# A change to a kernel

A Trainium2 kernel in raw Bass. Each change is traced through the code before it is run; then its result is given, and at the end why.

## The inputs

From the reference program:

~~~python
D_MODEL = 1024
BATCH = 1
SEQ = 1024
DEPTH = 1
HEAD_DIM = 64
D_ATTN = D_MODEL // 2
N_HEADS = D_ATTN // HEAD_DIM
DILATED_GROUPS = ((128, 1), (512, 4), (2048, 16))
N_GROUPS = len(DILATED_GROUPS)
N_QKV = 3 * N_GROUPS * N_HEADS * HEAD_DIM
D_HYENA = D_MODEL // 2
HYENA_ORDER = 2
FILTER_EMB = 33
FILTER_WIDTH = 64
DECAY_TARGET = 1e-2
FAST_DECAY_PCT = 0.3
SLOW_DECAY_PCT = 1.5
N_IN = N_QKV + D_ATTN + 3 * D_HYENA + D_HYENA + 2 * D_MODEL
DEEPNORM_ALPHA = (2 * DEPTH) ** 0.25
DEEPNORM_BETA = (8 * DEPTH) ** -0.25
LN_EPS = 1e-5
D_MIX = D_MODEL
SSM_WIDTH = D_MIX // 2
SSM_GROUP = 16
SSM_GROUPS = SSM_WIDTH // SSM_GROUP
SSM_STATE = 64
MLA_HEADS = 4
QK_NOPE = 128
QK_ROPE = 64
QK_DIM = QK_NOPE + QK_ROPE
V_HEAD = 128
MLA_WIDTH = MLA_HEADS * V_HEAD
Q_LORA = 256
KV_LORA = 128
PLE_DIM = 256
ROPE_THETA = 10000.0
Q_BLOCK = 128
RMS_EPS = 1e-6
DT_MIN = 1e-3
DT_MAX = 1e-1
MAX_POS_OFFSET = 4096
DEEPNORM_ALPHA_2 = (2 * DEPTH) ** 0.25
D_IN = sum(IN_SPLITS)
def setup_inputs(seed=0):
    out = dict(first_inputs(seed))
    for name, value in second_inputs(seed + 1).items():
        if name != "x":
            out[name + "_2"] = value
    return out
def setup_inputs(seed=0):
    import zlib
    import numpy as np
    out = dict(_drawn_inputs(seed))
    spreads = {}
    factors = {'b_ada': 4.304,
     'b_in': 5.459,
     'conv_b': 4.704,
     'filt_bias': 3.695,
     'b_out': 8.0,
     'ln_b': 5.656,
     'ln_emb_b_2': 2.901,
     'a_re_2': 64.0,
     'a_im_2': 64.0,
     'log_dt_2': 64.0,
     'b_re_2': 64.0,
     'b_im_2': 64.0,
     'c_re_2': 64.0,
     'c_im_2': 64.0,
     'w_glu_2': 7.655,
     'b_glu_2': 64.0,
     'q_norm_g_2': 8.0,
     'kv_norm_g_2': 8.0,
     'ln_b_2': 2.841}
    for name, (base, spread) in spreads.items():
        noise = np.random.default_rng([zlib.crc32(name.encode()), seed]).standard_normal(out[name].shape)
        drawn = base * np.exp(spread * noise) if base else spread * noise
        out[name] = __import__('jax').numpy.asarray(drawn.astype(out[name].dtype))
    for name, factor in factors.items():
        out[name] = (out[name] * factor).astype(out[name].dtype)
    return out
~~~

## The kernel

This version passes the check below. Parts that the changes do not touch are left out, as marked.

~~~python
import math
from contextlib import ExitStack
from dataclasses import dataclass
from typing import Callable
import numpy as np
import concourse.bass as bass
from concourse import mybir
fp32 = mybir.dt.float32
fp32r = mybir.dt.float32r
i32 = mybir.dt.int32
ALU = mybir.AluOpType
ACT = mybir.ActivationFunctionType
AX = mybir.AxisListType
P = 128
ARENA = 53200
S = 1024
D = 1024
KT = D // P
NT = S // P
# ... lines 20 to 88 left out
class Kernel:
# ... lines 90 to 94 left out
        self.PS = self.ctx.enter_context(nc.psum_tensor("banks", [P, 8, 512], fp32))
# ... lines 96 to 104 left out
    def at(self, off, *dims):
        assert off + int(np.prod(dims)) <= ARENA, (off, dims)
        return self.shaped(self.A[:, off:off + int(np.prod(dims))], dims)
    def part(self, name, off, *dims):
        n = int(np.prod(dims))
        assert off + n <= ARENA, (off, n)
        t = self.nc.alloc_sbuf_tensor_at(name, [P, n], fp32r, offset=self.base + 4 * off)
        return self.shaped(t[:, :], dims)
# ... lines 113 to 128 left out
def split_product(nc, out, lhs, rhs, start, stop):
    (lh, ll), (rh, rl) = lhs, rhs
    nc.tensor.matmul(out, ll, rh, start=start, stop=False)
    nc.tensor.matmul(out, lh, rl, start=False, stop=False)
    return nc.tensor.matmul(out, lh, rh, start=False, stop=stop)
# ... lines 134 to 136 left out
IDENT = 0
COLS1 = 128
COLS2 = COLS1 + 128
MODT = COLS2 + 64
GATE = MODT + 16
# ... lines 142 to 145 left out
HT = 1408
# ... lines 147 to 154 left out
MERGED, WRING = SLOT[5], SLOT[7]
# ... lines 156 to 161 left out
def reduced_sine_argument(nc, link, out, x, k, quarter=0.0, signal=None):
# ... lines 163 to 174 left out
def front(K):
    nc, io, PS = K.nc, K.io, K.PS
# ... lines 177 to 183 left out
    both = lambda slot, i: K.at(SLOT[slot] + CH * i, 2, CH)
    ident, cols1, cols2, modT, gate = K.at(IDENT, P), K.at(COLS1, N_COLS1), K.at(COLS2, 64), K.at(MODT, 16), K.at(GATE, D)
# ... lines 186 to 197 left out
    rows = K.at(o, 2, P); o += 2 * P
# ... lines 199 to 209 left out
    K.h_parts = [(K.part(f"h{c}_hi", HT_HI + 2 * S * c, 2, S), K.part(f"h{c}_rest", HT + 2 * S * c, 2, S)) for c in range(KT // 2)]
# ... lines 211 to 236 left out
    with ExitStack() as ctx:
# ... lines 238 to 244 left out
        var, std, nmr_ready, norm_a = s("var"), s("std"), s("nmr"), s("norm_a")
# ... lines 246 to 251 left out
        w_hi, w_rest, proj_mm, p_ready, conv_done, t_done, row_ready = s("w_hi"), s("w_rest"), s("proj"), s("p"), s("conv"), s("t"), s("row")
# ... lines 253 to 255 left out
        def _(sp):
# ... lines 257 to 266 left out
            sp.dma_start(ident, io["ident"]).then_inc(row1_in, 16)
# ... lines 268 to 284 left out
            for q in range(4):
                sp.dma_start(gate_bias[32 * q:32 * q + 32, :], bcast_rows(io["b_ada"][0, 2 * D + 256 * q:2 * D + 256 * q + 256], 32)).then_inc(bias_in, 16)
# ... lines 287 to 305 left out
            sp.dma_start(gate, bcast_rows(gate_rows[0])).then_inc(gate_in, 16)
# ... lines 307 to 333 left out
        def _(pool):
# ... lines 335 to 340 left out
            def rest(T):
                hi, lo = w_parts[T % 2]
                pool.wait_ge(w_hi, T + 1)
                nc.gpsimd.tensor_tensor(lo, w_slots[:, T % 2, :], hi.bitcast(fp32), ALU.subtract).then_inc(w_rest, 1)
# ... lines 345 to 358 left out
        def _(pe):
# ... lines 360 to 375 left out
            def filter_rows(stage, n):
# ... lines 377 to 383 left out
                elif n == 0:
                    pe.wait_ge(row_ready, 3)
# ... lines 386 to 427 left out
            def inverse(a, l):
# ... lines 429 to 431 left out
                H = spectrum(a, l)
# ... lines 433 to 448 left out
            def project(T, halves=(0, 1), rows=()):
                rows = dict(rows)
                if 0 in halves:
# ... lines 452 to 458 left out
                    if T >= 2:
                        if T - 2 < X2:
                            pe.wait_ge(row_ready, T - 1)
# ... lines 462 to 482 left out
            nc.tensor.transpose(PS[:, 7, 128:256], rows[:, 1, :], ident).then_inc(rows_tr, 1)
# ... lines 484 to 486 left out
            nc.tensor.transpose(PS[:, 7, 0:128], rows[:, 0, :], ident).then_inc(rows_tr, 1)
# ... lines 488 to 532 left out
        def _(act):
# ... lines 534 to 548 left out
            def modulation_rows(pair):
                act.wait_ge(mod_done, pair + 1)
                dst = mod[:, pair * 256:(pair + 1) * 256] if pair < 2 else gate_row
                nc.scalar.copy(dst, PS[:, 2, 0:256]).then_inc(mod_taken, 1)
            def deviations(h):
                act.wait_ge(var, h + 1)
                nc.scalar.activation(rstd[:, 4 * h:4 * h + 4], mv[:, 4 * h:4 * h + 4, 1], ACT.Sqrt).then_inc(std, 1)
# ... lines 556 to 558 left out
            def take_columns(n):
                act.wait_ge(tr_done, n + 1)
                nc.scalar.copy(hT[:, n % 8, n // 8 * 512:(n // 8 + 1) * 512], PS[:, 4 + n % 3, :]).then_inc(xt_taken, 1)
# ... lines 562 to 568 left out
            def round_h(n):
                h, c = n // 4, n % 4
                half = slice(h * 512, (h + 1) * 512)
# ... lines 572 to 575 left out
                nc.scalar.copy(K.h_parts[c][0][:, :, half], hT[:, 2 * c:2 * c + 2, half]).then_inc(h_hi, 1)
            def take_spectrum(stage, l):
# ... lines 578 to 582 left out
                nc.scalar.copy(K.at(SLOT[1] + 2 * CH * l, 2 * CH), flat(PS[:, 4 + 2 * (l % 2):6 + 2 * (l % 2), :])).then_inc(hs_ready, 1)
            def round_weights(T):
                act.wait_ge(w_in[T % 2], 16 * (T // 2 + 1))
                nc.scalar.copy(w_parts[T % 2][0], w_slots[:, T % 2, :]).then_inc(w_hi, 1)
            def take_rows(T):
# ... lines 588 to 593 left out
                last.then_inc(row_ready, 1)
            def take_projection(T):
# ... lines 596 to 608 left out
                for h in range(2):
                    act.wait_ge(proj_mm, 2 * T + h + 1)
                    half = slice(h * 512, (h + 1) * 512)
# ... lines 612 to 625 left out
            def take_inverse(a, l):
# ... lines 627 to 630 left out
                if a == 0:
                    nc.scalar.copy(dst, src).then_inc(iv_ready, 1)
# ... lines 633 to 650 left out
            act.dma_start(rows[47:63, 1, :], io["b_ada"][:, 0:2 * D].rearrange("o (n p) -> (o n) p", p=P)).then_inc(row1_in, 16)
# ... lines 652 to 704 left out
        def _(dve):
            chain = Count(order)
            def link(ins, signal=None):
                signal = signal or chain
                signal.by(ins)
                dve.wait_ge(signal.sem, signal.n)
# ... lines 711 to 721 left out
            def statistics(i):
                dve.wait_ge(x_in[i // 2], 16)
                nc.vector.bn_stats(stats[:, i, 0:6], xr[i // 4][:, i % 4, 0:512])
                link(nc.vector.bn_stats(stats[:, i, 6:12], xr[i // 4][:, i % 4, 512:1024]))
# ... lines 726 to 729 left out
            def reciprocals(h):
                part = slice(4 * h, 4 * h + 4)
                dve.wait_ge(std, h + 1)
# ... lines 733 to 780 left out
            def multiply(a, l):
                H = spectrum(a, l)
                hr, hi = H[:, 0, :], H[:, 1, :]
# ... lines 784 to 835 left out
            def rest_of_h(n):
                h, c = n // 4, n % 4
                hi, lo = K.h_parts[c]
                half = slice(h * 512, (h + 1) * 512)
                dve.wait_ge(h_hi, n + 1)
                nc.vector.tensor_tensor(lo[:, :, half], hT[:, 2 * c:2 * c + 2, half], hi[:, :, half].bitcast(fp32), ALU.subtract).then_inc(h_rest, 1)
            def rest_of_weights(T):
                dve.wait_ge(w_hi, T + 1)
                hi, lo = w_parts[T]
                nc.vector.tensor_tensor(lo, w_slots[:, T, :], hi.bitcast(fp32), ALU.subtract).then_inc(w_rest, 1)
# ... lines 846 to 915 left out
            dve.wait_ge(row_ready, 4)
# ... lines 917 to 929 left out
            dve.wait_ge(row_ready, 8)
# ... lines 931 to 970 left out
VECS = 1408 + 64
STEPS = VECS + 7 * D
def dilated_attention(K):
    nc, io, PS = K.nc, K.io, K.PS
# ... lines 975 to 1002 left out
    hT, cols1, ident = K.at(HT, KT, S), K.at(COLS1, N_COLS1), K.at(IDENT, P)
# ... lines 1004 to 1039 left out
        rows = [("v", j + 1, n) for n in range(4)] if j + 1 < pairs else []
# ... lines 1041 to 1045 left out
    with ExitStack() as ctx:
# ... lines 1047 to 1059 left out
        def _(sp):
# ... lines 1061 to 1085 left out
            for k in range(KT):
                sp.dma_start(K.at(WOUT + k * D, D), wout[:, k, :]).then_inc(K.wout_in[k], 16)
            for n, v in enumerate((io["b_out"][0], io["ln_g"][0], io["ln_b"][0], io["ln_emb_g_2"], io["ln_emb_b_2"])):
                sp.dma_start(K.at(VECS + n * D, D), bcast_rows(v)).then_inc(K.vec_in, 16)
        @block.gpsimd
        def _(pool):
            def rest(kind, T):
                pool.wait_ge(w_hi, turn(kind, T))
                hi, lo = (w_parts if kind == "w" else wy_parts)[T % 2]
                raw = (w_slots if kind == "w" else wy_slots)[:, T % 2, :]
                nc.gpsimd.tensor_tensor(lo, raw, hi.bitcast(fp32), ALU.subtract).then_inc(w_rest, 1)
# ... lines 1097 to 1242 left out
        def _(act):
            def round_weights(T):
                act.wait_ge(w_in[T % 2], 16 * ((T - TILES - 1) // 2 + 1))
                nc.scalar.copy(w_parts[T % 2][0], w_slots[:, T % 2, :]).then_inc(w_hi, 1)
            def round_branch_weights(m):
# ... lines 1248 to 1250 left out
                nc.scalar.copy(wy_parts[m % 2][0], wy_slots[:, m % 2, :]).then_inc(w_hi, 1)
            def take_projection(n):
# ... lines 1253 to 1265 left out
                func = ACT.Sigmoid if T >= QKV + 9 else ACT.Silu if t == 9 and T < QKV else ACT.Identity
                nc.scalar.activation(dst, src, func, bias=cols1[:, c:c + 1]).then_inc(proj_ready, 1)
            def exponentials(j, u):
# ... lines 1269 to 1271 left out
                st = st_b if strided else st_a
                act.wait_ge(nm_ready, U + 1)
                for h in range(2):
                    last = nc.scalar.activation(sb[:, h, 0:n], sb[:, h, 0:n], ACT.Exp, bias=nm[:, u % 2, h:h + 1], scale=0.125,
                                                accum_out=st[:, i, 2 + h:3 + h])
                last.then_inc(exp_done, 1)
            def take_output(j, q):
                act.wait_ge(pv_done, UNITS * j + 4 * q + 4)
                nc.scalar.copy(oT[:, 1 - q // 2, q % 2 * 512:(q % 2 + 1) * 512], PS[:, 4 + q % 2, :]).then_inc(o_ready, 1)
            round_weights(TILES + 1)
            act.wait_ge(K.yhy_out, 16)
            for j in range(pairs):
# ... lines 1284 to 1302 left out
                if j == 0:
                    act.wait_ge(sel_in, 32)
                    nc.scalar.copy(sel[0:36, :, :], sel_raw[0:36, :, :]).then_inc(sel_ready, 1)
                    act.wait_ge(sel_ready, 1)
                nc.scalar.copy(wrow[0:36, :], flat(PS[0:36, 4:6, :])).then_inc(wrow_hi, 1)
                for n in more[18:20]:
                    take_projection(n)
            def round_branch(raw, parts, c):
                nc.scalar.copy(parts[c][0], raw[c]).then_inc(y_hi, 1)
            def gate(v):
                nc.scalar.activation(v, v, ACT.Sigmoid).then_inc(sig_ready, 1)
# ... lines 1314 to 1323 left out
            gate(merged[:, 0, :])
            gate(merged[:, 1, :])
# ... lines 1326 to 1329 left out
            gate(merged[:, 2, :])
            gate(merged[:, 3, :])
            take_projection(2 * (QKV + 11) + 1)
            round_branch_weights(1)
            for k in range(4, KT):
                gate(merged[:, k, :])
            gate(gates[0])
# ... lines 1337 to 1358 left out
        def _(dve):
            chain = Count(order)
            diff, weighed, outputs = Count(comb_d), Count(wts_ready), Count(y_ready)
            def link(ins, signal=chain):
                signal.by(ins)
                dve.wait_ge(signal.sem, signal.n)
            def take_scores(j, u):
# ... lines 1366 to 1369 left out
                st = st_b if strided else st_a
# ... lines 1371 to 1375 left out
                for h in range(2):
                    nc.vector.tensor_tensor_reduce(out=sb[:, h, 0:n], in0=PS[:, h, 0:n], in1=bias[:, h, col:col + n],
                                                   scale=1.0, scalar=-3e38, op0=ALU.add, op1=ALU.max, accum_out=st[:, i, h:h + 1]).then_inc(s_taken, 1)
# ... lines 1379 to 1381 left out
                nc.vector.tensor_scalar(nm[:, u % 2, :], st[:, i, 0:2], -0.125, None, ALU.mult).then_inc(nm_ready, 1)
# ... lines 1383 to 1447 left out
            def branch_rest(raw, parts, n):
                hi, lo = parts[n % 2]
                dve.wait_ge(y_hi, n + 1)
                nc.vector.tensor_tensor(lo, raw[n % 2], hi.bitcast(fp32), ALU.subtract).then_inc(y_rest, 1)
            branch_rest(yhy_raw, yhy_parts, 0)
            branch_rest(yhy_raw, yhy_parts, 1)
            for m in range(32):
                k, half = m % 16 // 2, slice(m % 2 * 512, (m % 2 + 1) * 512)
# ... lines 1456 to 1459 left out
                out = merged[:, k, half]
                if m < 16:
                    dve.wait_ge(sig_ready, k + 1)
                    nc.vector.tensor_tensor(out, PS[:, m % 4, :], out, ALU.mult).then_inc(merged_ready, 1)
                else:
                    gate = gates[k][:, half]
                    if k:
                        dve.wait_ge(proj_ready, projected(QKV + 8 + k))
                    else:
                        dve.wait_ge(sig_ready, KT + 1)
                    link(nc.vector.tensor_tensor(gate, PS[:, m % 4, :], gate, ALU.mult))
                    dve.wait_ge(merged_ready, m - 15)
                    nc.vector.tensor_tensor(out, out, gate, ALU.add).then_inc(merged_ready, 1)
X2T = 11648
X2R = X2T + 8192
LATW = X2R
LAT = X2R + KT * 448
LATS = LAT + NT * 448
# ... lines 1478 to 1487 stand in the diff
        self.link(nc.vector.reciprocal(st[:, 15:16], st[:, 15:16]))
        self.link(nc.vector.scalar_tensor_tensor(row, row, st[:, 12:13], gamma, ALU.subtract, ALU.mult))
        self.link(nc.vector.scalar_tensor_tensor(row, row, st[:, 15:16], beta, ALU.mult, ALU.add), *([final] if final else []))
TC = 8
NCH = S // TC
S5M, QTAP, S5S = VECS, VECS + 4096, 10688
S5T, S5W, S5TMP, S5U, S5X, S5G, S5B = 28032, 32128, 36224, 38272, 42368, 46464, 50560
EARLY = 28544
def output_and_states(K):
    nc, io, PS = K.nc, K.io, K.PS
    vec = K.at(VECS, 5, D)
    xin = K.at(VECS + 5 * D, 2, D)
    work = K.at(VECS + 7 * D, 2, D)
    stat = K.at(S5T, 16)
    gate, merged, ident, cols2 = K.at(GATE, D), K.at(MERGED, KT, S), K.at(IDENT, P), K.at(COLS2, 64)
    wout = K.at(WOUT, KT, D)
    x2r, x2T = K.at(X2R, NT, D), K.at(X2T, KT, S)
# ... lines 1505 to 1530 left out
    K.x2_rows = nc.dram_tensor("x2_rows", (P, NT * D), fp32, kind="Internal").ap()
    over_c = lambda a: a.unsqueeze(2).to_broadcast([P, 16, 16])
    y_bank = [2, 3, 4, 5, 6, 7, 2, 3]
    with ExitStack() as ctx:
        s = lambda n: K.sem("os_" + n)
        x_in, mm, t_read, x_used, order = [s("x_in0"), s("x_in1")], s("mm"), s("t_read"), s("x_used"), s("order")
        var, std, row_ready, tr, tr_taken = s("var"), s("std"), s("row"), s("tr"), s("tr_taken")
        rows_out, lat_in, lat_mm, lat_ready = s("rows_out"), s("lat_in"), s("lat_mm"), s("lat")
        wxs_in, b_in, c_in, ds_in, aorder = s("wxs_in"), s("b_in"), s("c_in"), s("ds_in"), s("aorder")
        c_tr, c_ready, xs_mm, xs_ready, u_tr, u_ready = s("c_tr"), s("c_ready"), s("xs_mm"), s("xs_ready"), s("u_tr"), s("u_ready")
# ... lines 1541 to 1551 left out
        def _(sp):
# ... lines 1553 to 1556 left out
            def spill(r):
                sp.wait_ge(row_ready, r + 1)
                sp.dma_start(K.x2_rows[:, r * D:(r + 1) * D], x2r[:, r, :]).then_inc(rows_out, 16)
# ... lines 1560 to 1585 left out
        def _(pe):
# ... lines 1587 to 1596 left out
            def to_columns(r):
                pe.wait_ge(row_ready, r + 1)
                for g in range(2):
# ... lines 1600 to 1602 left out
                    for i in range(4):
                        k = 4 * g + i
                        last = nc.tensor.transpose(PS[:, 4 + n % 4, i * P:(i + 1) * P], x2r[:, r, k * P:(k + 1) * P], ident)
# ... lines 1606 to 1628 left out
            for n in range(2):
                for q in range(4):
                    last = nc.tensor.transpose(PS[:, 6 + n, q * P:(q + 1) * P], craw[:, n, q, :], ident)
# ... lines 1632 to 1636 left out
            for n in range(8):
                q, g2 = n // 2, n % 2
                for i in range(4):
                    g = 2 * (4 * q + i) + g2
                    last = nc.tensor.transpose(PS[:, n, i * P:(i + 1) * P], xs[:, g, :, :], ident)
                last.then_inc(u_tr, 1)
            pe.wait_ge(wt_ready, 1)
            for n in range(8):
                pe.wait_ge(u_ready, n + 1)
                q, ri = n // 2, n % 2
                for i in range(4):
                    last = nc.tensor.transpose(PS[:, n, i * P:(i + 1) * P], (WTr, WTi)[ri][:, 4 * q + i, :, :], ident)
                last.then_inc(w_tr, 1)
            pe.wait_ge(kb_ready, 1)
            for n in range(8):
                pe.wait_ge(w_ready, n + 1)
                q, g2 = n // 2, n % 2
                half = slice(64 * g2, 64 * g2 + 64)
                for i in range(4):
                    j = 4 * q + i
                    nc.tensor.matmul(PS[0:16, n, i * P:(i + 1) * P], kB[half, 0, j, :], QR[half, j, 0:8, :], start=True, stop=False)
                    last = nc.tensor.matmul(PS[0:16, n, i * P:(i + 1) * P], kB[half, 1, j, :], QN[half, j, 0:8, :], start=False, stop=True)
                last.then_inc(k_mm, 1)
            for n in range(8):
                pe.wait_ge(k_ready, n + 1)
                q, ri = n // 2, n % 2
                for i in range(4):
                    j = 4 * q + i
                    for g2 in range(2):
                        half = slice(64 * g2, 64 * g2 + 64)
                        last = nc.tensor.matmul(PS[half, n, i * P:(i + 1) * P], W[:, j, ri, half], U[:, g2, j, :], start=True, stop=True)
# ... lines 1668 to 1674 left out
            def outputs(q):
# ... lines 1676 to 1681 left out
                for i in range(4):
# ... lines 1683 to 1685 left out
                    for state, taps in ((G[0], QR), (G[1], QN)):
                        for g2 in range(2):
                            half = slice(64 * g2, 64 * g2 + 64)
                            last = nc.tensor.matmul(out(g2, i), state[half, j, :], taps[half, j, 1:9, :], start=False, stop=(taps is QN))
# ... lines 1690 to 1703 left out
        def _(act):
            def take_columns(r):
                for g in range(2):
                    n = 2 * r + g
                    act.wait_ge(tr, n + 1)
                    nc.scalar.copy(x2T[:, 4 * g:4 * g + 4, r:S:8], PS[:, 4 + n % 4, :].rearrange("p (a b) -> p a b", b=P)).then_inc(tr_taken, 1)
            def deviation(n):
                act.wait_ge(var, n + 1)
                nc.scalar.activation(stat[:, 15:16], stat[:, 14:15], ACT.Sqrt).then_inc(std, 1)
            def take_inputs(t):
                act.wait_ge(xs_mm, t + 1)
                nc.scalar.copy(xs[:, :, t, :], PS[:, t % 6, :].rearrange("p (g c) -> p g c", c=16)).then_inc(xs_ready, 1)
# ... lines 1716 to 1735 left out
            for n in range(8):
# ... lines 1737 to 1739 left out
                nc.scalar.copy(U[:, n % 2, 4 * (n // 2):4 * (n // 2) + 4, :], PS[:, n, :].rearrange("p (a b) -> p a b", b=P)).then_inc(u_ready, 1)
            for n in range(8):
                act.wait_ge(w_tr, n + 1)
                nc.scalar.copy(W[:, 4 * (n // 2):4 * (n // 2) + 4, n % 2, :], PS[:, n, :].rearrange("p (a b) -> p a b", b=P)).then_inc(w_ready, 1)
            for n in range(8):
                act.wait_ge(k_mm, n + 1)
                nc.scalar.copy(Ksb[0:16, n % 2, 4 * (n // 2):4 * (n // 2) + 4, :], PS[0:16, n, :].rearrange("p (a b) -> p a b", b=P)).then_inc(k_ready, 1)
            act.wait_ge(rows_out, 16 * NT)
            for i in range(NT):
# ... lines 1749 to 1753 left out
                nc.scalar.copy(lat[:, i, :], PS[:, i % 2, 0:448]).then_inc(lat_ready, 1)
# ... lines 1755 to 1770 left out
        def _(dve):
            chain = Count(order)
            def link(ins, signal=chain):
                signal.by(ins)
                dve.wait_ge(signal.sem, signal.n)
# ... lines 1776 to 1834 left out
            norm = RowNorm(nc, dve, link, stat, Count(var), std)
# ... lines 1836 to 1845 left out
            for r in range(NT):
                dve.wait_ge(x_in[r % 2], 16 * (r // 2 + 1))
                row = x2r[:, r, :]
# ... lines 1849 to 1940 left out
YG, YGT, YST, GMT, SECW = 28032, 32128, 36224, 40320, 44416
# ... lines 1942 to 1953 left out
def project_second(K, gelu_done, y_ready, lat_ready):
    nc, io, PS = K.nc, K.io, K.PS
    ident, cols2, x2T = K.at(IDENT, P), K.at(COLS2, 64), K.at(X2T, KT, S)
    cqT, ckvT, kr_parts = K.at(CQT, 2, S), K.at(CKVT, S), K.part("key_rope", KRT, S)
    K.kr_parts = kr_parts
# ... lines 1959 to 1967 left out
    sg = K.at(YG, 2, 512)
# ... lines 1969 to 2006 left out
    def remainders(pool):
        for T in range(8):
            pool.wait_ge(w_hi, T + 1)
            hi, lo = w_split[w_at(T)]
            nc.gpsimd.tensor_tensor(lo, w_raw[w_at(T)], hi.bitcast(fp32), ALU.subtract).then_inc(w_rest, 1)
    def products(pe):
# ... lines 2013 to 2038 left out
        nc.tensor.transpose(PS[:, 7, 0:NT], posf[0:NT, :], ident[0:NT, 0:NT]).then_inc(pos_tr, 1)
# ... lines 2040 to 2060 left out
    def round_columns(k):
        nc.scalar.copy(x_parts[k][0], x2T[:, k, :]).then_inc(x_hi, 1)
    def round_weights(act, T):
        act.wait_ge(w_in[T % 2], 16 * (T // 2 + 1))
        nc.scalar.copy(w_split[w_at(T)][0], w_raw[w_at(T)]).then_inc(w_hi, 1)
    def evictions(act):
# ... lines 2067 to 2076 left out
        for n in range(8):
# ... lines 2078 to 2080 left out
            nc.scalar.copy(dst, PS[:, y_tr_bank[n], :].rearrange("p (a b) -> p a b", b=P)).then_inc(y_taken, 1)
# ... lines 2082 to 2088 left out
        nc.scalar.activation(rinv, rinv, ACT.Sqrt).then_inc(rms_ready, 1)
        for n in range(8):
# ... lines 2091 to 2094 left out
            nc.scalar.activation(sg[:, n % 2, :], PS[:, 6 + h, :], ACT.Sigmoid, bias=cols2[:, 32 + c:33 + c]).then_inc(glu_sig, 1)
# ... lines 2096 to 2103 left out
    def rest_of_columns(dve, k):
        hi, lo = x_parts[k]
        dve.wait_ge(x_hi, rounded.index(k) + 1)
        nc.vector.tensor_tensor(lo, x2T[:, k, :], hi.bitcast(fp32), ALU.subtract).then_inc(x_rest, 1)
    def vectors(dve):
        chain = Count(order)
        def link(ins, signal=chain):
            signal.by(ins)
            dve.wait_ge(signal.sem, signal.n)
# ... lines 2113 to 2140 left out
        for n in range(8):
# ... lines 2142 to 2147 left out
            nc.vector.tensor_tensor(d, d, sg[:, n % 2, :], ALU.mult).then_inc(ys_ready, 1)
# ... lines 2149 to 2155 left out
def latent_attention(K):
    nc, io, PS = K.nc, K.io, K.PS
    ident = K.at(IDENT, P)
# ... lines 2159 to 2175 left out
    K.y_raw = [K.at(place, 2, S) for place in (YST, YST + 2 * S, YMT, YMT + 2 * S)]
    K.o_raw = [K.at(X2R + 2 * D * i, 2, D) for i in range(4)]
    K.y_parts = [(K.part(f"so_y{i}_hi", y_places[i], 2, S), K.part(f"so_y{i}_rest", place, 2, S))
                 for i, place in enumerate((YST, YST + 2 * S, YMT, YMT + 2 * S))]
    K.o_parts = [(K.part(f"so_o{i}_hi", X2T + 2 * D * i, 2, D), K.part(f"so_o{i}_rest", X2R + 2 * D * i, 2, D)) for i in range(4)]
# ... lines 2181 to 2202 left out
    def up_parts(h, n):
        hi, lo = (qn, kn, qr)[n // 2][h % 2]
        cols = slice(n % 2 * 512, n % 2 * 512 + 512)
        return hi[:, cols], lo[:, cols]
    with ExitStack() as ctx:
# ... lines 2208 to 2214 left out
        def _(sp):
            sp.dma_start(causal, io["causal"]).then_inc(causal_in, 16)
            w_out = io["w_out_2"][0].rearrange("(k p) n -> p k n", p=P)
            sp.dma_start(K.at(X2R, 3, D), w_out[:, 0:3, :]).then_inc(wout_in, 16)
            sp.dma_start(K.at(X2R + 4 * D, 3, D), w_out[:, 4:7, :]).then_inc(wout_in, 16)
            sp.wait_ge(v_mm, NT)
            sp.dma_start(K.at(X2R + 3 * D, D), w_out[:, 3, :]).then_inc(wout_in, 16)
            sp.wait_ge(t_done, up_job[MLA_HEADS - 1, 3] + 1)
            sp.dma_start(K.at(X2R + 7 * D, D), w_out[:, 7, :]).then_inc(wout_in, 16)
            sp.wait_ge(wout_in, 64)
        @block.gpsimd
        def _(pool):
            for j in range(2):
                nc.gpsimd.memset(qr[j][1][64:128, :].bitcast(fp32), 0.0).then_inc(rest_clear, 1)
            for i in range(2):
                for j, (raw, (hi, lo)) in enumerate(((K.y_raw[i], K.y_parts[i]), (K.o_raw[i], K.o_parts[i]))):
                    pool.wait_ge(mix_hi, 2 * i + j + 1)
                    nc.gpsimd.tensor_tensor(lo, raw, hi.bitcast(fp32), ALU.subtract)
        @block.tensor
        def _(pe):
# ... lines 2235 to 2245 left out
            def scores(u):
# ... lines 2247 to 2253 left out
                rows = slice(i * P, (i + 1) * P)
# ... lines 2255 to 2265 left out
            def project_up(g):
# ... lines 2267 to 2269 left out
                out, cols = PS[:, 4 + g % 2, :], slice(n % 2 * 512, n % 2 * 512 + 512)
# ... lines 2271 to 2275 left out
                else:
                    for i in range(4):
                        row = rope_rows[h // 2][:, 4 * (n % 2) + i, h % 2, :]
                        for half in (slice(0, 64), slice(64, 128)):
                            last = nc.tensor.matmul(PS[half, 4 + g % 2, i * P:(i + 1) * P], row, ident, start=True, stop=True)
                last.then_inc(t_done, 1)
            def transposes(g):
# ... lines 2283 to 2285 left out
                for b in range(b0, b1):
                    src = sb[:, which % 2, b * P:(b + 1) * P] if kind == "p" else orow[:, b, :]
                    last = nc.tensor.transpose(PS[:, 4 + g % 2, (b - b0) * P:(b - b0 + 1) * P], src, ident)
# ... lines 2289 to 2318 left out
        def _(act):
            for i in range(NT):
                act.wait_ge(v_mm, i + 1)
                nc.scalar.copy(vr[:, i, :], PS[:, i % 4, :]).then_inc(v_ready, 1)
            def round_up(g):
                _, h, n, _ = t_jobs[g]
                act.wait_ge(t_done, g + 1)
                nc.scalar.copy(up_parts(h, n)[0], PS[:, 4 + g % 2, :]).then_inc(up_hi, 1)
            for g in range(UPS):
                round_up(g)
            for step in range(len(units) + 2):
# ... lines 2330 to 2349 left out
                if LAST + 1 <= step < LAST + 5:
                    i, j = divmod(step - LAST - 1, 2)
                    raw, (hi, _) = (K.o_raw[i], K.o_parts[i]) if j else (K.y_raw[i], K.y_parts[i])
                    nc.scalar.copy(hi, raw).then_inc(mix_hi, 1)
        @block.vector
        def _(dve):
            chain = Count(order)
            def link(ins, signal=chain):
                signal.by(ins)
                dve.wait_ge(signal.sem, signal.n)
# ... lines 2360 to 2374 left out
            def rest_of_up(g):
                _, h, n, _ = t_jobs[g]
                dve.wait_ge(up_hi, UPS * h + n + 1)
                hi, lo = up_parts(h, n)
                half = slice(0, 64 if n >= 4 else P)
                nc.vector.tensor_tensor(lo[half, :], PS[half, 4 + g % 2, :], hi[half, :].bitcast(fp32), ALU.subtract).then_inc(t_taken, 1)
# ... lines 2381 to 2383 left out
            def take(g, dst, gate=None):
                dve.wait_ge(t_done, g + 1)
                src = PS[:, 4 + g % 2, 0:dst.shape[1]]
                if gate is None:
                    nc.vector.tensor_copy(dst, src).then_inc(t_taken, 1)
                else:
                    nc.vector.tensor_tensor(dst, src, gate, ALU.mult).then_inc(t_taken, 1)
# ... lines 2391 to 2410 left out
                    nc.vector.reciprocal(rl[:, u:u + 1], l[:, u:u + 1]).then_inc(rl_ready, 1)
                if step >= 2 and units[step - 2][1] == NT - 1:
                    h = units[step - 2][0]
                    for n, g in enumerate(range(out_job[h], out_job[h] + 2)):
                        take(g, ymT[:, h, n * 512:(n + 1) * 512], gmT[:, h, n * 512:(n + 1) * 512])
                if next_up(step) is not None:
                    rest_of_up(next_up(step))
def second_output(K):
    nc, io, PS = K.nc, K.io, K.PS
    ident = K.at(IDENT, P)
    x2r = K.at(YG, NT, D)
    y_parts, o_parts = K.y_parts, K.o_parts
    o = GMT + 4 * 2 * S
    places = [o + D * i for i in range(3)] + [VECS + D * i for i in range(4)] + [ROPE]
    assert o + 3 * D <= ARENA and VECS + 4 * D <= YMT and YST + 4 * S <= GMT
# ... lines 2426 to 2432 stand in the diff
    flat = lambda banks: banks.rearrange("p a b -> p (a b)")
# ... lines 2434 to 2441 stand in the diff
        def _(pool):
            for r in range(NT):
                pool.dma_start(x2r[:, r, :], K.x2_rows[:, r * D:(r + 1) * D]).then_inc(row_in[r], 16)
        @block.sync
# ... lines 2446 to 2452 stand in the diff
                sp.dma_start(vec[:, n, :], bcast_rows(io[name][0])).then_inc(vec_in, 16)
            for r in range(NT):
                sp.wait_ge(row_ready, r + 1)
                sp.dma_start(out_class[:, r, :], x2r[:, r, :]).then_inc(K.out_done, 16)
            sp.wait_ge(K.out_done, 16 * NT)
        @block.tensor
        def _(pe):
            def mixed(r, k, h):
                return split_product(nc, PS[:, 2 * (r % 4) + h, :], tuple(v[:, k % 2, r:S:8] for v in y_parts[k // 2]),
                                     tuple(v[:, k % 2, h * 512:(h + 1) * 512] for v in o_parts[k // 2]), k == 0, k == KT - 1)
            for k in range(KT):
                if k >= 4 and k % 2 == 0:
                    pe.wait_ge(rest_ready, k - 2)
                for r in range(4):
                    for h in range(2):
# ... lines 2468 to 2490 stand in the diff
                    pe.wait_ge(sig, r)
# ... lines 2492 to 2518 stand in the diff
                nc.scalar.copy(y_parts[i][0], K.y_raw[i]).then_inc(hi_ready, 1)
                nc.scalar.copy(o_parts[i][0], K.o_raw[i]).then_inc(hi_ready, 1)
# ... lines 2521 to 2545 stand in the diff
            def link(ins, signal=chain):
                signal.by(ins)
                dve.wait_ge(signal.sem, signal.n)
            norm = RowNorm(nc, dve, link, stat, Count(var), std)
            u, used, rows = Count(u_ready), Count(pp_used), Count(row_ready)
            for i in range(2, 4):
# ... lines 2552 to 2574 stand in the diff
                link(nc.vector.tensor_tensor(x2r[:, r, :], x2r[:, r, :], sg[:, r % 2, :], ALU.add))
# ... lines 2576 to 2581 stand in the diff
        steps = [lambda: front(K),
                 lambda: dilated_attention(K),
                 lambda: output_and_states(K),
                 lambda: latent_attention(K),
                 lambda: second_output(K)]
        for step in steps:
            step()
            K.end_phase()
INPUTS = ["x", "c", "w_ada", "b_ada", "w_in", "b_in", "conv_w", "conv_b", "filt_w1", "filt_b1", "filt_w2", "filt_b2",
          "filt_w3", "filt_b3", "filt_w4", "filt_freq", "filt_bias", "w_proj_attn", "w_proj_hyena", "w_out", "b_out",
          "ln_g", "ln_b", "p_2", "positions_2", "ln_emb_g_2", "ln_emb_b_2", "w_in_2", "a_re_2", "a_im_2", "log_dt_2",
          "b_re_2", "b_im_2", "c_re_2", "c_im_2", "d_skip_2", "w_glu_2", "b_glu_2", "q_norm_g_2", "w_uq_2",
          "kv_norm_g_2", "w_ukv_2", "w_out_2", "w_pg_2", "w_pp_2", "ln_g_2", "ln_b_2"]
def kernel(**inputs):
    import concourse.bacc as bacc
    from concourse.bass_utils import run_bass_kernel_spmd as run
# ... lines 2598 to 2603 left out
    io["out"] = nc.dram_tensor("out_x", (1, S, D), fp32, kind="ExternalOutput").ap()
# ... lines 2605 to 2607 left out
~~~

## The check

Each version is built for the chip and then run in the instruction-level simulator with its race detector on. The run must end, and the outputs must be finite and agree with the reference within bounds. A version can fail by a data race, a semaphore race, a deadlock, NaN or inf, wrong values, a read of memory that it has not written, or a refusal by the build. The simulator fills memory that was never written with NaN and refuses most reads of bytes that still belong to an earlier tile.

## Change 1, to the kernel above

~~~diff
--- before.py
+++ after.py
@@ -1478,10 +1478,12 @@
 class RowNorm:
     def __init__(self, nc, dve, link, stat, var_signal, std_sem):
         self.nc, self.dve, self.link, self.stat, self.var, self.std = nc, dve, link, stat, var_signal, std_sem
-    def __call__(self, row, gamma, beta, final=None):
+    def statistics(self, row, h):
+        self.link(self.nc.vector.bn_stats(self.stat[:, 6 * h:6 * h + 6], row[:, 512 * h:512 * h + 512]))
+    def __call__(self, row, gamma, beta, final=None, measured=False):
         nc, st = self.nc, self.stat
-        self.link(nc.vector.bn_stats(st[:, 0:6], row[:, 0:512]))
-        self.link(nc.vector.bn_stats(st[:, 6:12], row[:, 512:1024]))
+        for h in range(0 if measured else 2):
+            self.statistics(row, h)
         self.link(nc.vector.bn_aggr(st[:, 12:14], st[:, 0:12]))
         self.link(nc.vector.tensor_scalar(st[:, 14:15], st[:, 13:14], 1e-5, None, ALU.add), self.var)
         self.dve.wait_ge(self.std, self.var.n)
@@ -2426,7 +2428,9 @@
     wpg = [K.at(place, D) for place in places]
     g_parts = [(K.part(f"so_g{k}_hi", X2T + D * k, D), K.part(f"so_g{k}_rest", place, D)) for k, place in enumerate(places)]
     stat = K.at(ROPE + D, 16)
-    prow, pT, wpp, vec = K.at(X2R, NT, 256), K.at(X2R + 2048, 2, NT, P), K.at(X2R + 4096, 2, D), K.at(X2R + 6144, 2, D)
+    prow, wpp, vec = K.at(X2R, NT, 256), K.at(X2R + 4096, 2, D), K.at(X2R + 6144, 2, D)
+    p_parts = K.part("so_p_hi", X2R + 2048, 2, NT, P), K.part("so_p_rest", GMT + 2 * S, 2, NT, P)
+    wpp_parts = K.part("so_wpp_hi", GMT + 4 * S, 2, D), K.part("so_wpp_rest", X2R + 4096, 2, D)
     u_parts = [(K.part(f"so_u{j}_hi", YST + 2 * D * j, D), K.part(f"so_u{j}_rest", YST + 2 * D * j + D, D)) for j in range(2)]
     sg = K.at(GMT, 2, D)
     out_class = io["out"][0].rearrange("(n r) d -> n r d", r=8)
@@ -2434,8 +2438,9 @@
     with ExitStack() as ctx:
         s = lambda n: K.sem("so_" + n)
         wpp_in, p_in, vec_in, order, hi_ready, rest_ready, g_hi, g_rest = (s(n) for n in ("wpp_in", "p_in", "vec_in", "order", "hi", "rest", "g_hi", "g_rest"))
-        p_tr, p_taken, mix, u_ready, ut, u_hi, u_rest, pg, pp, sig, pp_used, var, std, row_ready = (s(n) for n in (
-            "p_tr", "p_taken", "mix", "u", "ut", "u_hi", "u_rest", "pg", "pp", "sig", "pp_used", "var", "std", "row"))
+        p_tr, mix, u_ready, ut, u_hi, u_rest, pg, pp, sig, pp_used, var, std, row_ready = (s(n) for n in (
+            "p_tr", "mix", "u", "ut", "u_hi", "u_rest", "pg", "pp", "sig", "pp_used", "var", "std", "row"))
+        mix_last, p_hi, p_rest, wpp_hi, wpp_rest = s("mix_last"), s("p_hi"), s("p_rest"), s("wpp_hi"), s("wpp_rest")
         row_in, wpg_in = [s(f"row_in{r}") for r in range(NT)], [s(f"wpg_in{k}") for k in range(KT)]
         block = ctx.enter_context(nc.Block())
         @block.gpsimd
@@ -2446,7 +2451,7 @@
         def _(sp):
             for k in range(KT):
                 sp.dma_start(wpg[k], io["w_pg_2"][0, k * P:(k + 1) * P, :]).then_inc(wpg_in[k], 16)
-            sp.wait_ge(mix, NT)
+            sp.wait_ge(mix_last, KT)
             sp.dma_start(prow, io["p_2"][0, 0].rearrange("(n r) e -> n r e", r=8)).then_inc(p_in, 16)
             sp.dma_start(wpp, io["w_pp_2"][0].rearrange("(k p) n -> p k n", p=P)).then_inc(wpp_in, 16)
             for n, name in enumerate(("ln_g_2", "ln_b_2")):
@@ -2468,23 +2473,51 @@
                         last = mixed(r, k, h)
                     if k == KT - 1:
                         last.then_inc(mix, 1)
-            for r in range(4, NT):
+            for r in range(4, NT - 1):
                 pe.wait_ge(u_ready, r - 3)
                 for h in range(2):
                     for k in range(KT):
                         last = mixed(r, k, h)
                 last.then_inc(mix, 1)
             def to_columns(r):
-                pe.wait_ge(u_ready, 8 if r < 2 else r + 1)
+                pe.wait_ge(u_ready, 5 + r if r < 2 else r + 1)
                 if r >= 2:
                     pe.wait_ge(u_rest, r - 1)
                 for k in range(KT):
                     last = nc.tensor.transpose(PS[:, 2 * (r % 2) + k // 4, k % 4 * P:(k % 4 + 1) * P], x2r[:, r, k * P:(k + 1) * P], ident)
                 last.then_inc(ut, 1)
+            def gate(r, k, h):
+                return split_product(nc, PS[:, 4 + h, :], tuple(v[:, k * P:(k + 1) * P] for v in u_parts[r % 2]),
+                                     tuple(v[:, h * 512:(h + 1) * 512] for v in g_parts[k]), k == 0, k == KT - 1)
+            def side_columns(n):
+                k, h = n // 2, n % 2
+                if n == 0:
+                    pe.wait_ge(p_in, 16)
+                if n >= 2:
+                    pe.wait_ge(p_rest, n - 1)
+                for i in range(4):
+                    last = nc.tensor.transpose(PS[:, 6 + h, i * P:(i + 1) * P], prow[:, 4 * h + i, k * P:(k + 1) * P], ident)
+                last.then_inc(p_tr, 1)
+            def side_product(r):
+                if r == 0:
+                    pe.wait_ge(wpp_rest, 1)
+                    pe.wait_ge(p_rest, 4)
+                else:
+                    pe.wait_ge(pp_used, r)
+                for h in range(2):
+                    for k in range(2):
+                        last = split_product(nc, PS[:, 6 + h, :], tuple(v[:, k, r, :] for v in p_parts),
+                                             tuple(v[:, k, h * 512:(h + 1) * 512] for v in wpp_parts), k == 0, k == 1)
+                last.then_inc(pp, 1)
             to_columns(0)
             to_columns(1)
-            for r in range(NT):
-                if 1 <= r < NT - 1:
+            pe.wait_ge(u_ready, NT - 4)
+            for k in range(KT):
+                for h in range(2):
+                    last = mixed(NT - 1, k, h)
+                last.then_inc(mix_last, 1)
+            for r in range(NT - 1):
+                if r >= 1:
                     to_columns(r + 1)
                 pe.wait_ge(u_rest, r + 1)
                 if r >= 1:
@@ -2492,27 +2525,27 @@
                 for k in range(KT):
                     if r == 0:
                         pe.wait_ge(g_rest, k + 1)
+                    if r == 0 and k == 6:
+                        side_columns(0)
+                        side_columns(1)
+                    if r == 1 and k == 4:
+                        side_product(0)
                     for h in range(2):
-                        last = split_product(nc, PS[:, 4 + h, :], tuple(v[:, k * P:(k + 1) * P] for v in u_parts[r % 2]),
-                                             tuple(v[:, h * 512:(h + 1) * 512] for v in g_parts[k]), k == 0, k == KT - 1)
+                        last = gate(r, k, h)
                 last.then_inc(pg, 1)
                 if r == 0:
-                    pe.wait_ge(p_in, 16)
-                    for n in range(4):
-                        k, h = n // 2, n % 2
-                        if n >= 2:
-                            pe.wait_ge(p_taken, n - 1)
-                        for i in range(4):
-                            last = nc.tensor.transpose(PS[:, 6 + h, i * P:(i + 1) * P], prow[:, 4 * h + i, k * P:(k + 1) * P], ident)
-                        last.then_inc(p_tr, 1)
-                    pe.wait_ge(wpp_in, 16)
-                    pe.wait_ge(p_taken, 4)
+                    side_columns(2)
+                    side_columns(3)
                 else:
-                    pe.wait_ge(pp_used, r)
-                for h in range(2):
-                    for k in range(2):
-                        last = nc.tensor.matmul(PS[:, 6 + h, :], pT[:, k, r, :], wpp[:, k, h * 512:(h + 1) * 512], start=(k == 0), stop=(k == 1))
-                last.then_inc(pp, 1)
+                    side_product(r)
+            pe.wait_ge(u_rest, NT)
+            pe.wait_ge(sig, NT - 1)
+            for h in range(2):
+                for k in range(KT):
+                    last = gate(NT - 1, k, h)
+                last.then_inc(pg, 1)
+                if h == 0:
+                    side_product(NT - 1)
         @block.scalar
         def _(act):
             for i in range(2, 4):
@@ -2521,25 +2554,38 @@
             def round_columns(r):
                 act.wait_ge(ut, r + 1)
                 nc.scalar.copy(u_parts[r % 2][0], flat(PS[:, 2 * (r % 2):2 * (r % 2) + 2, :])).then_inc(u_hi, 1)
-            act.wait_ge(mix, NT)
             for k in range(KT):
-                if k == 1:
-                    round_columns(0)
+                act.wait_ge(mix_last, k + 1)
                 act.wait_ge(wpg_in[k], 16)
                 nc.scalar.copy(g_parts[k][0], wpg[k]).then_inc(g_hi, 1)
-            round_columns(1)
-            for n in range(4):
+                if k in (1, 3):
+                    round_columns(k // 2)
+            def take_side_columns(n):
                 act.wait_ge(p_tr, n + 1)
-                nc.scalar.copy(pT[:, n // 2, 4 * (n % 2):4 * (n % 2) + 4, :], PS[:, 6 + n % 2, :].rearrange("p (a b) -> p a b", b=P)).then_inc(p_taken, 1)
-            for r in range(NT):
+                nc.scalar.copy(p_parts[0][:, n // 2, 4 * (n % 2):4 * (n % 2) + 4, :], PS[:, 6 + n % 2, :].rearrange("p (a b) -> p a b", b=P)).then_inc(p_hi, 1)
+            act.wait_ge(wpp_in, 16)
+            nc.scalar.copy(wpp_parts[0], wpp).then_inc(wpp_hi, 1)
+            take_side_columns(0)
+            take_side_columns(1)
+            for r in range(NT - 1):
                 act.wait_ge(pg, r + 1)
                 if r >= 2:
                     act.wait_ge(pp_used, r - 1)
                 nc.scalar.activation(sg[:, r % 2, :], flat(PS[:, 4:6, :]), ACT.Sigmoid).then_inc(sig, 1)
+                if r == 0:
+                    take_side_columns(2)
+                    take_side_columns(3)
                 if r + 2 < NT:
                     round_columns(r + 2)
                 act.wait_ge(var, r + 1)
                 nc.scalar.activation(stat[:, 15:16], stat[:, 14:15], ACT.Sqrt).then_inc(std, 1)
+            for h in range(2):
+                act.wait_ge(pg, NT + h)
+                if h == 0:
+                    act.wait_ge(pp_used, NT - 2)
+                nc.scalar.activation(sg[:, 1, h * 512:(h + 1) * 512], PS[:, 4 + h, :], ACT.Sigmoid).then_inc(sig, 1)
+            act.wait_ge(var, NT)
+            nc.scalar.activation(stat[:, 15:16], stat[:, 14:15], ACT.Sqrt).then_inc(std, 1)
         @block.vector
         def _(dve):
             chain = Count(order)
@@ -2552,23 +2598,37 @@
                 for j, (raw, (hi, lo)) in enumerate(((K.y_raw[i], y_parts[i]), (K.o_raw[i], o_parts[i]))):
                     dve.wait_ge(hi_ready, 2 * (i - 2) + j + 1)
                     nc.vector.tensor_tensor(lo, raw, hi.bitcast(fp32), ALU.subtract).then_inc(rest_ready, 1)
-            for r in range(NT):
+            def add_rows(r):
                 dve.wait_ge(row_in[r], 16)
-                dve.wait_ge(mix, r + 1)
+                if r < NT - 1:
+                    dve.wait_ge(mix, r + 1)
+                else:
+                    dve.wait_ge(mix_last, KT)
                 link(nc.vector.scalar_tensor_tensor(x2r[:, r, :], x2r[:, r, :], ALPHA, flat(PS[:, 2 * (r % 4):2 * (r % 4) + 2, :]), ALU.mult, ALU.add), u)
             def rest_of_columns(r):
                 hi, lo = u_parts[r % 2]
                 dve.wait_ge(u_hi, r + 1)
                 nc.vector.tensor_tensor(lo, flat(PS[:, 2 * (r % 2):2 * (r % 2) + 2, :]), hi.bitcast(fp32), ALU.subtract).then_inc(u_rest, 1)
+            def rest_of_side_columns(n):
+                hi, lo = (v[:, n // 2, 4 * (n % 2):4 * (n % 2) + 4, :] for v in p_parts)
+                dve.wait_ge(p_hi, n + 1)
+                nc.vector.tensor_tensor(lo, PS[:, 6 + n % 2, :].rearrange("p (a b) -> p a b", b=P), hi.bitcast(fp32), ALU.subtract).then_inc(p_rest, 1)
+            for r in range(NT - 1):
+                add_rows(r)
             for k in range(KT):
-                if k == 1:
-                    rest_of_columns(0)
+                if k == KT - 1:
+                    add_rows(NT - 1)
                 hi, lo = g_parts[k]
                 dve.wait_ge(g_hi, k + 1)
                 nc.vector.tensor_tensor(lo, wpg[k], hi.bitcast(fp32), ALU.subtract).then_inc(g_rest, 1)
-            rest_of_columns(1)
+                if k in (1, 3):
+                    rest_of_columns(k // 2)
+            dve.wait_ge(wpp_hi, 1)
+            nc.vector.tensor_tensor(wpp_parts[1], wpp, wpp_parts[0].bitcast(fp32), ALU.subtract).then_inc(wpp_rest, 1)
+            for n in range(4):
+                rest_of_side_columns(n)
             dve.wait_ge(vec_in, 32)
-            for r in range(NT):
+            for r in range(NT - 1):
                 dve.wait_ge(sig, r + 1)
                 dve.wait_ge(pp, r + 1)
                 link(nc.vector.tensor_tensor(sg[:, r % 2, :], flat(PS[:, 6:8, :]), sg[:, r % 2, :], ALU.mult), used)
@@ -2576,6 +2636,15 @@
                 if r + 2 < NT:
                     rest_of_columns(r + 2)
                 norm(x2r[:, r, :], vec[:, 0, :], vec[:, 1, :], rows)
+            row = x2r[:, NT - 1, :]
+            dve.wait_ge(pp, NT)
+            for h in range(2):
+                half = slice(h * 512, (h + 1) * 512)
+                dve.wait_ge(sig, NT + h)
+                link(nc.vector.tensor_tensor(sg[:, 1, half], PS[:, 6 + h, :], sg[:, 1, half], ALU.mult))
+                link(nc.vector.tensor_tensor(row[:, half], row[:, half], sg[:, 1, half], ALU.add))
+                norm.statistics(row, h)
+            norm(row, vec[:, 0, :], vec[:, 1, :], rows, measured=True)
 def hybrid_kernel(nc, io):
     K = Kernel(nc, io)
     with K.ctx:
~~~

### Trace

1. Hunks in order.
- `RowNorm`: the two `bn_stats` move into `statistics(row, h)`; `measured=True` skips them. Touches `stat[:, 0:12]`.
- Buffers: `pT` goes; `p_parts` (hi X2R+2048, rest GMT+2S) and `wpp_parts` (hi GMT+4S, rest over `wpp`) arrive.
- Semaphores: `p_taken` goes; `mix_last`, `p_hi`, `p_rest`, `wpp_hi`, `wpp_rest` arrive.
- SP: its loads wait `mix_last` 8 in place of `mix` 8.
- PE: row 7 is mixed k by k after `to_columns(0)` and `(1)`; side transposes 0 and 1 enter gate row 0 at k=6; side product 0 enters gate row 1 at k=4; the last gate row runs by halves. Banks 0 to 7.
- ACT: weight rounding follows `mix_last`; side columns and `wpp` are rounded; the last sigmoid is split.
- DVE: `add_rows(7)` moves to k=7 of the weight loop; new remainders; a split last row.

2. SBUF addresses. X2T=11648, X2R=19840, YST=36224, GMT=40320. `g_parts[k]` hi is X2T+1024k, exactly the hi columns of `o_parts[k//2]` at index k%2. Is it overwritten early? ACT does `act.wait_ge(mix_last, k + 1)`, and `mix_last` is incremented by the last matmul of row 7 at that k. The Trainium skill's TensorE page states that MATMULs start and complete in program order, so all earlier rows' reads are also over. Closed.

3. `u_parts[0]` covers YST to YST+2047, the rest of `y_parts[0]`, used at k=0,1. `round_columns(0)` comes after the wait for `mix_last` 2. `u_parts[1]` covers the rest of `y_parts[1]`, used at k=2,3, and is written after `mix_last` 4. Both close.

4. `prow`, p hi, `wpp` and `vec` occupy X2R+0, +2048, +4096 and +6144, each 2048 words, ending at YG=28032. They replace `o` rests; SP waits `mix_last` 8 before the loads, and p hi is written only after `p_tr`, itself after `p_in`. P rest is 42368 to 44415 and wpp hi 44416 to 46463, clear of `sg` (40320 to 42367). The exact `y_places` are left out, but every mixed read precedes `mix_last` 8, and these writes follow `p_in` or `wpp_in`. Closed.

5. Banks of the mixed rows. Row r uses banks 2*(r%4) and the next. `to_columns(0)` writes banks 0,1, last used by row 4, and waits `u_ready` 5, the increment of `add_rows(4)`. `to_columns(1)` writes banks 2,3 of row 5 after `u_ready` 6. Row 7 writes banks 6,7 of row 3 after `u_ready` 4. All hold.

6. Gate row 0 writes banks 4,5, last held by mixed row 6. Is `add_rows(6)` finished? PE waits `u_rest` 1, incremented by `rest_of_columns(0)` after DVE has run `add_rows(0)` to `(6)` and waited on each through `link`. Closed.

7. Banks 6,7 next. They hold mixed row 7 until `add_rows(7)` reads `flat(PS[:, 2 * (r % 4):2 * (r % 4) + 2, :])`, which is banks 6 and 7 for r=7. The next writer is `side_columns(0)` into `PS[:, 6 + h, ...]`, bank 6, then `side_columns(1)` into bank 7. Does a wait order that write behind the read?

8. PE before `side_columns(0)`: `u_rest` 1, `g_rest` 1 to 7 (at k=6, `pe.wait_ge(g_rest, k + 1)` is 7), and `p_in` 16. Earlier it waited `u_ready` up to 6, and `NT - 4` = 4. DVE order in the weight loop: k=6 makes `g_rest` 7; then k=7 runs `if k == KT - 1: add_rows(NT - 1)`, then makes `g_rest` 8. So `g_rest` 7 is earlier in DVE's stream than the read of banks 6,7, and says nothing of it.

9. Can `p_in` supply the order? SP issues it after `sp.wait_ge(mix_last, KT)`, and `mix_last` is incremented by PE alone. `add_rows(7)` waits on that same `mix_last` 8, on `row_in[7]`, and on its place in the DVE stream. The two are siblings of one event. `side_columns` for n=0 and 1 has no `u_ready` wait; n>=2 waits `p_rest`, too late. The old text had `u_ready` 8 inside `to_columns(0)`, and the diff lowers that to `5 + r`. `to_columns(7)`, which waits `u_ready` 8, comes only at gate row 6. Hence PE's transposes into banks 6,7 and DVE's read of them are unordered. The DMA's delay probably puts the read first in time, but no semaphore does. The Trainium skill's PSUM page says the hardware does not arbitrate a TensorE write and a VectorE access in one bank and quadrant.

10. Remaining semaphore chain. `side_columns(2)` waits `p_rest` 1 and `(3)` waits 2; DVE makes these after `p_hi` 1 and 2, which ACT makes after `wpp_in`. ACT rounds columns 2,3 after sigmoid 0, which needs only `pg` 1; PE issued those transposes next. DVE reaches `p_rest` 4, and `side_product(0)` at gate row 1 gives `pp` 1. No cycle appears.

11. Later rows. `round_columns(2)` overwrites `u_parts[0]` after `pg` 1. At gate row 6 PE issues `to_columns(7)`, ACT rounds it in its r=5 trip, and DVE makes `u_rest` 8 in its r=5 trip. PE's last part waits `u_rest` 8 and `sig` 7.

12. Last row. `pg` reaches 8 and 9 for the halves; ACT waits `NT + h`, 8 and 9, and makes `sig` 8 and 9; DVE waits the same. `sg[:, 1]` was last read by row 5's add. Is `pp_used` 6 alone too early, since that increment is the multiply before the add? ACT also waited `var` 7 in trip 6, from the norm of row 6, after that add. Closed. `side_product(7)` waits `pp_used` 7. The half statistics fill `stat` 0:12 before `bn_aggr`.

13. Weighing. The address reuse, counts and split last row close. The one open place is `side_columns(0)` and `(1)` against `add_rows(7)` on banks 6 and 7: no chain orders them on any schedule, since `g_rest` 7 precedes the read. With the race detector on, a data race over PSUM is the expected failure, even if the simulated timing would leave values right.

Verdict before the run: it fails with a data race (chance of passing: 7 in 100).

### Result

The version failed with a data race.

~~~text
PsumBankConflict: PSUM bank conflict (core 0): PE WRITE(banks) and the earlier DVE READ(banks) both use PSUM bank 6, partitions 0-31, and nothing orders them: the earlier instruction is DVE instruction #1694 and engine PE is only synchronized with DVE instructions through #1693.
Prior Instruction I-15278 : DVE TensorScalarPtr wait:S[so_mix_last]>=8 out=[dt.float32@arena_set+35200:[[53200, 128], [1, 1024]]] in=[dt.float32@arena_set+35200:[[53200, 128], [1, 1024]], 1.189207115002721, dt.float32@banks_set+3072:[[4096, 128], [1, 1024]]] op0=AluOpType.mult reverse0=False op1=AluOpType.add reverse1=False apply_transpose=False is_tensor_scalar_addr=False is_scalar_tensor_tensor=True is_tensor_tensor_scan=False negate_second_output=False  update:S[so_u]++1
Current Instruction I-14578 :  PE Matmult wait:S[so_p_in]>=16 out=[dt.float32@banks_set+3072:[[4096, 128], [1, 128]]] in=[dt.float32@arena_set:[[53200, 128], [1, 128]], dt.float32@arena_set+19840:[[53200, 128], [1, 128]]] start_tensor_calc=True stop_tensor_calc=True is_transpose=True tile_size=(128, 128) tile_position=(0, 0) 
~~~

## Trying a fix

Step 9 found this: `so_u`, which DVE #1694 increments, is the `add_rows(7)` read of banks 6 and 7, and PE's `side_columns(0)` transpose into bank 6 carries only the `so_p_in` wait of 16. PE knows DVE through #1693, before that read; `u_ready` 8 must precede the write.

~~~diff
--- before.py
+++ after.py
@@ -2493,4 +2493,5 @@
                 k, h = n // 2, n % 2
                 if n == 0:
+                    pe.wait_ge(u_ready, NT)
                     pe.wait_ge(p_in, 16)
                 if n >= 2:
~~~

`u_ready` reaches 8 only when `add_rows(7)` completes, so both side transposes, into banks 6 and 7, follow its read. DVE needs `mix_last` 8, `row_in[7]` and `g_hi` 7 to get there; PE issued the mixing earlier and ACT's rounding needs nothing from the side columns, so no cycle arises. The count 8 is the last one. The remaining risk is a second fault hidden behind this one, in the rounded side buffers or the split last row. Chance of passing: 90 in 100.

The patched version passed the check.

The run confirms that `u_ready` 8 closes the conflict and that no other fault shows in the simulator; the patched version was not run on a chip. The patch cures the fault and takes back no line of the change. PE may now pause at k=6 of gate row 0 until `add_rows(7)` ends, where k=7's wait for `g_rest` 8 would have held it anyway. `side_columns(1)` follows in PE's stream, so bank 7 needs no wait of its own.

## Why change 1 failed

Before the change, `to_columns(0)` waited `u_ready` 8 ahead of every gate and side transpose, and so protected banks 6 and 7; the diff lowers this to `5 + r`.

The deciding rule is the message's bank ordering. The PSUM page of the Trainium skill agrees that a TensorE write and a VectorE read in one bank and quadrant collide without arbitration, so on a chip an overlap would raise an error and could spoil the read; the DMA's delay probably makes overlap unlikely (inferred, not run).

The trace in hindsight. The forecast before the first run was right, and by the right cause. Steps 7 to 9 decided it and hold: the bank, `g_rest` 7 preceding the read, and `p_in` as a sibling of the read under `mix_last` 8.

Step 4 noted that `y_places` is left out and argued from the order of the reads and writes instead. The patched version settles the doubts of steps 10 to 12 for the simulator: no deadlock and no fault in the split last row.

To carry over. When a consumer's read of PSUM banks is moved later in its engine's stream, or a wait that covered it is lowered, check that every later writer of those banks on another engine is ordered after that read, by a wait on the read's own increment or on one that can only follow the read; a DMA released by the same producer event does not supply it.
